# A change to a kernel

A Trainium2 kernel in raw Bass. Each change is traced through the code before it is run; then its result is given, and at the end why.

## The inputs

From the reference program:

~~~python
D_MODEL = 1024
BATCH = 1
SEQ = 512
DEPTH = 2
DEC_BATCH = 1
DEC_SEQ = 512
PAST_LEN = 128
MLA_HEADS = 8
MLA_NOPE = 64
MLA_ROPE = 32
MLA_V = 64
Q_LORA = 256
KV_LORA = 128
ROPE_THETA = 10000.0
Q_BLOCK = 128
GDN_HEADS = 8
GDN_DK = 64
GDN_DV = 64
CONV_WIDTH = 3
CHUNK = 64
D_FF = -(-8 * D_MODEL // (3 * 256)) * 256
NORM_EPS = 1e-6
MIX_WIDTH = MLA_HEADS * MLA_V + GDN_HEADS * GDN_DV
QKV_CH = GDN_HEADS * (2 * GDN_DK + GDN_DV)
IN_SPLITS = (Q_LORA, KV_LORA, MLA_ROPE, QKV_CH, GDN_HEADS * GDN_DV, 2 * GDN_HEADS, 2 * GDN_HEADS)
IN_COLS = sum(IN_SPLITS)
IN_SPLIT_POINTS = tuple(int(v) for v in np.cumsum(IN_SPLITS)[:-1])
kernel_name = "hymba_mla_gdn_bidir_encoder"
_drawn_inputs = setup_inputs
def setup_inputs(seed: int = 0) -> dict:
    key = jax.random.key(seed)
    ks = jax.random.split(key, 20)
    f32 = jnp.float32
    def w(k, shape, fan_in):
        return jax.random.normal(k, shape, f32) * (fan_in ** -0.5)
    def gain(k, shape):
        return 1.0 + 0.02 * jax.random.normal(k, shape, f32)
    dt = jnp.exp(jax.random.uniform(ks[12], (DEPTH, 2, GDN_HEADS), f32, math.log(1e-3), math.log(1e-1)))
    return {
        "x_prompt": jax.random.normal(ks[0], (BATCH, SEQ, D_MODEL), f32),
        "x_sample": jax.random.normal(ks[1], (DEC_BATCH, DEC_SEQ, D_MODEL), f32),
        "norm_attn": gain(ks[2], (DEPTH, D_MODEL)),
        "w_in": w(ks[3], (DEPTH, D_MODEL, IN_COLS), D_MODEL),
        "q_norm": gain(ks[4], (DEPTH, Q_LORA)),
        "w_q_up": w(ks[5], (DEPTH, Q_LORA, MLA_HEADS * (MLA_NOPE + MLA_ROPE)), Q_LORA),
        "kv_norm": gain(ks[6], (DEPTH, KV_LORA)),
        "w_kv_up": w(ks[7], (DEPTH, KV_LORA, MLA_HEADS * (MLA_NOPE + MLA_V)), KV_LORA),
        "conv_w": w(ks[8], (DEPTH, CONV_WIDTH, QKV_CH), CONV_WIDTH),
        "a_log": jnp.log(jax.random.uniform(ks[9], (DEPTH, 2, GDN_HEADS), f32, 1.0, 16.0)),
        "dt_bias": dt + jnp.log(-jnp.expm1(-dt)),
        "gdn_norm": gain(ks[10], (DEPTH, GDN_DV)),
        "w_out": w(ks[11], (DEPTH, MIX_WIDTH, D_MODEL), MIX_WIDTH),
        "norm_ffn": gain(ks[13], (DEPTH, D_MODEL)),
        "w_gate": w(ks[14], (DEPTH, D_MODEL, D_FF), D_MODEL),
        "w_up": w(ks[15], (DEPTH, D_MODEL, D_FF), D_MODEL),
        "w_down": w(ks[16], (DEPTH, D_FF, D_MODEL), D_FF),
        "norm_final": gain(ks[17], (D_MODEL,)),
    }
def setup_inputs(seed=0):
    import zlib
    import numpy as np
    out = dict(_drawn_inputs(seed))
    spreads = {}
    factors = {'q_norm': 8.0, 'kv_norm': 8.0, 'gdn_norm': 3.859, 'norm_ffn': 2.701, 'norm_final': 2.867}
    for name, (base, spread) in spreads.items():
        noise = np.random.default_rng([zlib.crc32(name.encode()), seed]).standard_normal(out[name].shape)
        drawn = base * np.exp(spread * noise) if base else spread * noise
        out[name] = __import__('jax').numpy.asarray(drawn.astype(out[name].dtype))
    for name, factor in factors.items():
        out[name] = (out[name] * factor).astype(out[name].dtype)
    return out
~~~

## The kernel

This version passes the check below. Parts that the changes do not touch are left out, as marked.

~~~python
from contextlib import ExitStack
import numpy as np
import concourse.bass as bass
from concourse import mybir
F32 = mybir.dt.float32
F32R = mybir.dt.float32r
ALU = mybir.AluOpType
ACT = mybir.ActivationFunctionType
AX_X = mybir.AxisListType.X
P = 128
D = 1024
KD = D // P
S = 512
NSEQ = 2
DEPTH = 2
HEADS = 8
NOPE, ROPE, DV = 64, 32, 64
QK = NOPE + ROPE
Q_LORA, KV_LORA = 256, 128
FF = 2816
NF = FF // P
EPS = 1e-6
ATT_SCALE = float(QK) ** -0.5
CH = 64
NCH = S // CH
PAIRS = HEADS // 2
SW = PAIRS * CH
BD = PAIRS * P
LEVELS = 6
DOWN_K = (8, 7, 7)
W_IN, W_Q, W_KV, W_OUT, W_GU, W_DOWN = 20, 2, 2, KD, 2 * NF, 3 * KD
B_Q = W_IN
B_KV = B_Q + W_Q
B_OUT = B_KV + W_KV
B_GU = B_OUT + W_OUT
B_DOWN = B_GU + W_GU
BLOCKS = B_DOWN + W_DOWN
BW = KD * P
T_Q = W_IN
T_KN = T_Q + HEADS
T_V = T_KN + HEADS
T_OUT = T_V + S // P
T_GU = T_OUT + KD
T_DOWN = T_GU + 2 * NF
TILES = T_DOWN + KD
L_LAT, L_Y, L_FFN, L_A = KD, KD + 3, KD + 7, 2 * KD + 7
SPLITS = L_A + NF
TMPS = L_A
N_FFN, SUMS = 1, 2
Q_FFN, SQUARES = KD, 2 * KD
PT_QLAT, PT_KVLAT, PT_MISC, PT_Q, PT_K, PT_V, PT_Z = 0, 2, 3, 4, 8, 12, 16
LAT_SQ_AT, LAT_SUM_AT = 6, 10
ROW_B = 32
C_NF, C_QN, C_KVN, C_CONV, C_DT, C_ALOG, C_GN = 0, 8, 10, 11, 47, 48, 49
NPAR = 50
def constants():
    t = np.arange(CH)
    cols, at = [], {}
    def add(name, m):
        full = np.zeros((P, m.shape[1]), np.float32)
        full[:m.shape[0]] = m
        at[name] = (sum(c.shape[1] for c in cols), m.shape[1])
        cols.append(full)
    def two(m):
        return np.kron(np.eye(2), m)
# ... lines 66 to 72 left out
    add("upto0", np.tile(le, (2, 1)))
    add("upto1", np.tile(ge, (2, 1)))
    add("eye_pair", np.tile(np.eye(CH), (2, 1)))
# ... lines 76 to 100 left out
def build(nc, xT, w_in, w_q, w_kv, w_out, w_gu, w_down, par, gains, const, out):
    _, at = constants()
    with ExitStack() as ctx:
# ... lines 104 to 106 left out
        def take(name, shape, dt=F32):
            nonlocal pos
            n = int(np.prod(shape[1:]))
            assert pos + n <= total, (name, pos + n, total)
            t = nc.alloc_sbuf_tensor_at(name, shape, dt, offset=base + 4 * pos)
            pos += (n + 7) // 8 * 8
            return t
        X = take("X", [P, NSEQ, KD, S])
# ... lines 115 to 120 left out
        C = take("C", [P, const.shape[1]])
        PAR = take("PAR", [P, NPAR])
        GAIN = take("GAIN", [P, DEPTH + 1, KD])
        NEGA = take("NEGA", [P, 1])
# ... lines 125 to 129 left out
        PRJ = take("PRJ", [P, W_IN, S])
        O = PRJ[:, 0:4, :]
# ... lines 132 to 135 left out
        LAT = take("LAT", [P, 5, S])
        pos = here
        KH = take("KH", [QK, HEADS, S])
        QH = take("QH", [QK, HEADS, S])
        V = take("V", [P, S // P, HEADS * DV])
        VS = take("VS", [P, 2, S // P, DV])
        here, pos = pos, h_at + PAIRS * S
        RT = take("RT", [P, 2, S])
        pos = here
        pos = work
        PEXP = take("PEXP", [P, 2, S])
        PT = take("PT", [P, S // P, S])
        pos = work
        GT = take("GT", [P, NCH, 16])
        G = take("G", [P, S])
# ... lines 151 to 155 left out
        gdn = []
# ... lines 157 to 179 left out
        SG = take("SG", [P, 2, S])
        def c(name, rows=slice(0, P)):
            a, n = at[name]
            return C[rows, a:a + n]
        def pairs(ap):
            return ap.rearrange("p (q t) -> p q t", q=PAIRS)
        def halves(ap):
            return ap.rearrange("p (q h t) -> p q h t", q=PAIRS, h=2)
        def twice(ap):
            return pairs(ap).unsqueeze(2).to_broadcast([P, PAIRS, 2, CH])
        def spread(ap, n, w=CH):
            return ap.unsqueeze(2).to_broadcast([P, n, w])
        def each(ap, n=PAIRS, w=CH):
            return ap.unsqueeze(1).to_broadcast([P, n, w])
        def tile_of(t, i, rows=slice(0, P)):
            return t[rows, bass.ds(i, 1), :].rearrange("p o t -> p (o t)")
        def x_tile(s, k):
            return X[:, bass.ds(s, 1), k, :].rearrange("p o t -> p (o t)")
        bank = [ctx.enter_context(nc.psum_tensor(f"bank{i}", [P, S], F32)) for i in range(8)]
        ss_bank = bank[7]
        def sem(name):
            return ctx.enter_context(nc.semaphore(name))
# ... lines 202 to 212 left out
        krope_parts, krope_ready = sem("krope_parts"), sem("krope_ready")
        qrope_parts, qrope_ready, qnope_ready = sem("qrope_parts"), sem("qrope_ready"), sem("qnope_ready")
        head_staged = sem("head_staged")
# ... lines 216 to 224 left out
        lat_sq, lat_sum, lat_ln, lat_rstd = sem("lat_sq_ready"), sem("lat_sum_ready"), sem("lat_ln"), sem("lat_rstd_ready")
        head_sq, head_sum, head_ln, head_rstd = (
            sem("head_sq_ready"), sem("head_sum_ready"), sem("head_ln"), sem("head_rstd_ready"))
        gated_step, fin_ready = sem("gated_step"), sem("fin_ready")
        idle = {str(x.engine): sem(f"idle_{i}") for i, x in enumerate((nc.tensor, nc.vector, nc.scalar, nc.gpsimd))}
        per_dir = ("staged kv_staged decay_rhs decay_psum beta_psum decay_exp cols_exp dtm db kbe_qg kk_psum "
                   "mt_at nat_psum kv masked b1_psum y_psum y_ready z_psum zt_psum t_ready tt_ready ks_psum r_ready vn_psum "
                   "vn_ready su_psum o_psum scaled state_new o_added").split()
        gs = [{n: sem(f"{n}{d}") for n in per_dir} for d in range(2)]
        B = [bank[0:3] + bank[6:7], bank[3:6] + bank[7:8]]
        def wait_x(e, it, half):
            for b in range(2):
                e.wait_ge(tile_free[b], it * (TILES // 2) + (half * (T_GU // 2) + 1))
        def wait_tile_out(e, it, t):
            e.wait_ge(tile_free[t % 2], it * (TILES // 2) + (t // 2 + 2))
        def alone(e):
            e.sem_inc(idle[str(e.engine)], 1)
        block = ctx.enter_context(nc.Block())
        @block.sync
        def _(e):
# ... lines 245 to 250 left out
            with e.Fori(0, DEPTH) as L, e.Fori(0, NSEQ) as s:
                it = L * NSEQ + s
                def load(b, slot, src, width):
                    e.wait_ge(w_lo, it * BLOCKS + (b + 1))
                    e.dma_start(Wraw[:, slot, 0:width], src).then_inc(w_loaded[slot], 16)
                def load_pair(i, b0, n, w, width):
                    for j in range(2):
                        load(i + (b0 + j), j, w[bass.ds(L * n + i + j, 1), :, :].rearrange("o p n -> p (o n)"), width)
                def loads(b0, n, w, width, first=0):
                    with e.Fori(first, n // 2) as half:
                        load_pair(half * 2, b0, n, w, width)
# ... lines 262 to 285 left out
        def _(e):
            e.wait_ge(const_loaded, 32)
            e.wait_ge(x_loaded[0], 16)
            def square(inp, q0, k):
                e.wait_ge(sq_used, q0 + (k + 1 + (k == 0)))
                alone(e)
                e.activation(sq[:, k % 2, :], inp, ACT.Square).then_inc(sq_ready, 1)
            def root(n0, n, q0, k, width):
                e.wait_ge(sq_used, q0 + (k + 2))
                e.activation(rstd[:, :], ss_bank[:, :], ACT.Ln, scale=1.0 / width, bias=c("eps"))\
                    .then_inc(ln_ready, 1)
                e.wait_ge(ln_ready, n0 + (n + 2))
                e.activation(rstd[:, :], rstd[:, :], ACT.Exp, scale=-0.5).then_inc(rstd_ready, 1)
            def split_attn(m, k):
                e.wait_ge(tmp_ready, m + (k + 1))
                e.activation(H_hi[:, k, :], tmp[:, k % 2, :], ACT.Copy).then_inc(hi_ready, 1)
# ... lines 302 to 307 left out
            with e.Fori(0, DEPTH) as L, e.Fori(0, NSEQ) as s:
                it = e.snap(L * NSEQ + s)
                n0, q0, l0, m0 = it * SUMS, it * SQUARES, it * SPLITS, it * TMPS
                b0, t0 = it * BLOCKS, it * TILES
                def split_w(b, slot, width, used):
                    e.wait_ge(w_loaded[slot], b0 * 8 + ((b - slot) * 8 + 16))
                    if used is not None:
                        e.wait_ge(used[0], used[1])
                    e.activation(Whi[:, slot, 0:width], Wraw[:, slot, 0:width], ACT.Copy).then_inc(w_hi, 1)
                def after_tile(t):
                    return tile_ready, t0 + (t + 1)
                def split_tmp(l, dst):
                    e.wait_ge(tmp_ready, m0 + (l + 1))
                    e.activation(dst, tmp[:, l % 2, :], ACT.Copy).then_inc(hi_ready, 1)
                split_w(0, 0, BW, (down_part, it * (2 * KD) + 1))
                wait_x(e, it, 0)
                split_w(1, 1, BW, None)
                for t in range(W_IN):
# ... lines 326 to 337 left out
                    elif t == LAT_SUM_AT + 1:
# ... lines 339 to 342 left out
                        e.wait_ge(lat_ln, it * 2 + 2)
                        e.activation(LAT[:, 3:5, :], LAT[:, 3:5, :], ACT.Exp, scale=-0.5).then_inc(lat_rstd, 1)
                    elif t == W_IN - 3:
                        for k in range(2):
# ... lines 347 to 349 left out
                for h in range(HEADS):
                    e.wait_ge(tile_ready, t0 + (T_Q + h + 1))
                    e.activation(QH[0:64, h, :], bank[h % 2][0:64, :], ACT.Copy).then_inc(qnope_ready, 1)
                    if h % PAIRS == PAIRS - 1:
                        split_w(B_KV + h // PAIRS, h // PAIRS, S, None)
                e.wait_ge(krope_parts, it * 3 + 3)
                e.activation(KH[64:96, :, :], RT[64:96, 0:1, :].to_broadcast([ROPE, HEADS, S]), ACT.Copy)\
                    .then_inc(krope_ready, 1)
                split_w(B_OUT, 0, BW, after_tile(T_KN + 7))
                for t in range(T_V, T_V + S // P):
                    e.wait_ge(tile_ready, t0 + (t + 1))
                    e.activation(V[:, t - T_V, :], bank[t % 2][:, :], ACT.Copy).then_inc(tile_free[t % 2], 1)
                split_w(B_OUT + 1, 1, BW, after_tile(T_V + 3))
                def outputs_high(hp):
                    e.wait_ge(pv_done[1], it * PAIRS + hp + 2)
                    alone(e)
                    e.activation(tile_of(H_hi, hp), bank[6][:, :], ACT.Copy).then_inc(yhi_ready, 1)
                def attend(hp, first):
                    for odd in range(2):
                        h4 = (it * HEADS + hp * 2 + odd) * 4
                        def evict(j):
                            e.wait_ge(pt_psum, h4 + (j + 1))
                            e.activation(PT[:, :, j * P:(j + 1) * P],
                                         bank[4 + j % 2][:, :].rearrange("p (k q) -> p k q", k=4), ACT.Copy)\
                                .then_inc(pt_ready, 1)
                        for j in range(4):
                            e.wait_ge(bias_ready, h4 + (j + 1))
                            if j >= 2:
                                e.wait_ge(pt_psum, h4 + (j - 1))
                            e.activation(PEXP[:, j % 2, :], bank[2 + j % 2][:, :], ACT.Exp, bias=stat[:, j, 1:2],
                                         scale=ATT_SCALE, accum_out=stat[:, j, 2:3]).then_inc(exp_ready, 1)
                            if j:
                                evict(j - 1)
                            if j == 1 and not odd and not first:
                                outputs_high(hp - 1)
                        evict(3)
                attend(0, True)
                with e.Fori(1, PAIRS) as hp:
                    attend(hp, False)
                outputs_high(PAIRS - 1)
                e.wait_ge(par_loaded, it * 16 + 16)
                e.wait_ge(g_zero, it + 1)
                e.activation(G2[0:16, 0, :], PRJ[0:16, PT_MISC, :], ACT.Abs, bias=PAR[0:16, C_DT:C_DT + 1])\
                    .then_inc(gate_step, 1)
                e.wait_ge(gate_step, it * 5 + 1)
                e.activation(G2[0:16, 0, :], G2[0:16, 0, :], ACT.Exp, scale=-1.0).then_inc(gate_step, 1)
                e.activation(NEGA[0:16, :], PAR[0:16, C_ALOG:C_ALOG + 1], ACT.Exp).then_inc(gate_step, 1)
                e.activation(G[32:48, :], PRJ[32:48, PT_MISC, :], ACT.Sigmoid).then_inc(gate_step, 1)
# ... lines 398 to 400 left out
                def head_norms(done, n, b0, width):
                    for t in range(n):
                        e.wait_ge(head_sum, it * 12 + (done + t + 1))
                        e.activation(RS8[:, t, :], bank[b0 + t][:, :], ACT.Ln, scale=1.0 / width, bias=c("eps"))\
                            .then_inc(head_ln, 1)
                    for t in range(0, n, 2):
                        e.wait_ge(head_ln, it * 12 + (done + t + 2))
                        e.activation(RS8[:, t:t + 2, :], RS8[:, t:t + 2, :], ACT.Exp, scale=-0.5)\
                            .then_inc(head_rstd, 1)
# ... lines 410 to 415 left out
                def chunk_of(d, n):
                    return (NCH - 1) - n if d else n
                def stage_cols(d, n):
                    for to, fr in ((4, 8), (12, 0)):
                        e.activation(gdn[d]["col"][:, to:to + 4],
                                     GT[:, bass.ds(chunk_of(d, n), 1), fr + d * 4:fr + d * 4 + 4]
                                     .rearrange("p o g -> p (o g)"), ACT.Copy).then_inc(gs[d]["staged"], 1)
                def stage_kq(d, n):
                    for i, t in enumerate((PT_K, PT_Q)):
                        e.activation(gdn[d]["kq"][:, :, i, :], PRJ[:, t:t + PAIRS, bass.ds(chunk_of(d, n) * CH, CH)],
                                     ACT.Copy)
                def stage_diagonal(d, n, nm, t):
                    for h in range(2):
                        rows = slice(h * CH, h * CH + CH)
                        cp = e.activation(halves(gdn[d][nm][:, :])[rows, :, h, :],
                                          PRJ[rows, t:t + PAIRS, bass.ds(chunk_of(d, n) * CH, CH)], ACT.Copy)
                    cp.then_inc(gs[d]["kv_staged"], 1)
                def decays(st):
                    for d in range(2):
                        g, q = gdn[d], gs[d]
                        e.wait_ge(q["decay_psum"], st + 1)
                        e.activation(g["dte"][:, :], B[d][3][:, :], ACT.Exp).then_inc(q["decay_exp"], 1)
                        e.wait_ge(q["beta_psum"], st + 1)
                        e.activation(g["col"][:, 0:4], B[d][1][:, SW:SW + 4], ACT.Exp)
                        e.activation(g["col"][:, 8:12], B[d][1][:, SW + 4:SW + 8], ACT.Exp).then_inc(q["cols_exp"], 1)
                def step(n, last):
                    st = e.snap(it * NCH + n)
                    for l in range(1, LEVELS):
                        for d in range(2):
                            g, q = gdn[d], gs[d]
                            e.wait_ge(q["y_psum"], st * 5 + l)
                            e.activation(g["ys"][:, :], B[d][0][:, :], ACT.Copy).then_inc(q["y_ready"], 1)
                        for d in range(0 if last else 2):
                            g, q = gdn[d], gs[d]
                            if l == 1:
                                e.wait_ge(q["kbe_qg"], st * 2 + 2)
                                alone(e)
                                stage_kq(d, n + 1)
                            elif l == 2:
                                stage_diagonal(d, n + 1, "kc", PT_K)
                            elif l == 4:
                                e.wait_ge(q["scaled"], st + 1)
                                alone(e)
                                stage_cols(d, n + 1)
                            elif l == 5:
                                e.wait_ge(q["zt_psum"], st * 5 + 5)
                                alone(e)
                                stage_diagonal(d, n + 1, "vc", PT_V)
                    for d in range(2):
                        g, q = gdn[d], gs[d]
                        e.wait_ge(q["vn_psum"], st + 1)
                        e.activation(g["vn"][:, :], B[d][1][:, :], ACT.Copy).then_inc(q["vn_ready"], 1)
                    if not last:
                        decays(st + 1)
# ... lines 470 to 517 left out
                def down_w(j, r):
                    b = j * 3 + (B_DOWN + r)
                    if r == 0:
                        used = down_part, it * (2 * KD) + (j * 2 + 1)
                    elif r == 1:
                        used = tile_ready, t0 + (j + T_DOWN)
                    else:
                        used = down_part, it * (2 * KD) + (j * 2 + 2)
                    return b, used
# ... lines 527 to 548 left out
        def _(e):
            e.wait_ge(const_loaded, 32)
            def low_attn(l, k):
                e.wait_ge(hi_ready, l + (k + 1))
                e.tensor_tensor(H_lo[:, k, :], tmp[:, k % 2, :], H_hi[:, k, :].bitcast(F32), ALU.subtract)\
                    .then_inc(lo_ready, 1)
            for k in range(KD):
                low_attn(0, k)
            with e.Fori(0, DEPTH) as L, e.Fori(0, NSEQ) as s:
                it = e.snap(L * NSEQ + s)
                l0, b0, t0 = it * SPLITS, it * BLOCKS, it * TILES
                def low_w(b, slot, width):
                    e.wait_ge(w_hi, b0 + (b + 1))
                    e.tensor_tensor(Wlo[:, slot, 0:width], Wraw[:, slot, 0:width],
                                    Whi[:, slot, 0:width].bitcast(F32), ALU.subtract).then_inc(w_lo, 1)
                def low_tmp(l, parity, dst, hi):
                    e.wait_ge(hi_ready, l0 + (l + 1))
                    e.tensor_tensor(dst, tmp[:, parity, :], hi.bitcast(F32), ALU.subtract).then_inc(lo_ready, 1)
# ... lines 567 to 572 left out
                for k in range(3):
                    low_tmp(L_LAT + k, (L_LAT + k) % 2, QN_lo[:, k, :], QN_hi[:, k, :])
                for j in range(2):
                    low_w(W_IN + j, j, BW)
                for b in range(2):
                    low_w(B_KV + b, b, S)
                for b in range(2):
                    low_w(B_OUT + b, b, BW)
                wait_tile_out(e, it, T_V + 2)
                wait_tile_out(e, it, T_V + 3)
                e.wait_ge(qrope_ready, it * HEADS + HEADS)
                e.wait_ge(qnope_ready, it * HEADS + HEADS)
                alone(e)
                with e.Fori(0, PAIRS) as hp:
                    for odd in range(2):
                        e.wait_ge(pv_done[odd], it * PAIRS + hp + 1)
                        alone(e)
                        e.tensor_copy(RT[0:QK, odd, :], tile_of(QH, hp * 2 + odd, slice(0, QK))).then_inc(head_staged, 1)
                        e.tensor_copy(VS[:, odd, :, :], V[:, :, bass.ds((hp * 2 + odd) * DV, DV)])\
                            .then_inc(head_staged, 1)
                e.wait_ge(ylo_ready, it * PAIRS + PAIRS + 1)
                alone(e)
                e.memset(G[0:48, :], 0.0).then_inc(g_zero, 1)
                e.wait_ge(gate_step, it * 5 + 5)
                e.wait_ge(decay_step, it * 3 + 3)
                alone(e)
                e.memset(O, 0.0).then_inc(o_zero, 1)
                for d in range(2):
                    for n in ("kc", "vc", "st"):
                        ms = e.memset(gdn[d][n][:, :], 0.0)
                    ms.then_inc(gs[d]["state_new"], 1)
                def decay_rhs(st):
                    for d in range(2):
                        g, q = gdn[d], gs[d]
                        e.wait_ge(q["staged"], st * 2 + 2)
                        e.tensor_tensor(pairs(g["rr"][:, 0:SW]), spread(g["col"][:, 12:16], PAIRS),
                                        each(c(f"upto{d}")), ALU.mult).then_inc(q["decay_rhs"], 1)
                        e.tensor_tensor(pairs(g["rr"][:, SW:]), spread(g["col"][:, 4:8], PAIRS),
                                        each(c("eye_pair")), ALU.mult).then_inc(q["decay_rhs"], 1)
                def step(n, last):
                    st = e.snap(it * NCH + n)
                    for l in range(LEVELS):
                        for d in range(2):
                            g, q = gdn[d], gs[d]
                            if l == 0:
                                e.wait_ge(q["mt_at"], st * 2 + 1)
                            elif l == 2:
                                e.wait_ge(q["tt_ready"], st * 6 + 1)
                            elif l > 2:
                                e.wait_ge(q["y_psum"], st * 5 + (l - 2))
                            join = c(f"join{d}{l}").rearrange("p (h t) -> p h t", h=2).unsqueeze(1)
                            e.tensor_tensor(halves(g["ml"][:, l % 2, :]), twice(g["mt"]),
                                            join.to_broadcast([P, PAIRS, 2, CH]), ALU.mult).then_inc(q["masked"], 1)
                    for d in range(2):
                        g, q = gdn[d], gs[d]
                        e.wait_ge(q["cols_exp"], st + 1)
                        e.wait_ge(q["state_new"], st + it + 1)
                        e.wait_ge(q["kbe_qg"], st * 2 + 2)
                        e.wait_ge(q["masked"], st * 6 + 6)
                        e.tensor_tensor(pairs(g["ssc"][:, :]), pairs(g["st"][:, :]),
                                        spread(g["col"][:, 8:12], PAIRS, P), ALU.mult).then_inc(q["scaled"], 1)
                    if not last:
                        decay_rhs(st + 1)
# ... lines 636 to 647 left out
                def gate_up(f, last):
                    for j in range(2):
                        for m in range(2):
                            if last and j:
                                low_w(B_DOWN + m, m, DOWN_K[m] * P)
                            else:
                                low_w((f + j) * 2 + (B_GU + 2 + m), m, BW)
                        a = (lambda t: t[:, f + j, :]) if last else (lambda t: tile_of(t, f + j))
                        low_tmp(f + (L_A + j), (L_A + j) % 2, a(A_lo), a(A_hi))
# ... lines 657 to 667 left out
        def _(e):
            e.wait_ge(const_loaded, 32)
            e.wait_ge(x_loaded[0], 16)
            def normalise_attn(inp, gain, n, l, k):
                e.wait_ge(rstd_ready, n + 1)
                e.wait_ge(lo_ready, l + (k + 1 + (k == 0)))
                alone(e)
                e.scalar_tensor_tensor(tmp[:, k % 2, :], inp, gain, rstd[:, :], ALU.mult, ALU.mult)\
                    .then_inc(tmp_ready, 1)
            for k in range(KD):
                normalise_attn(X[:, 0, k, :], GAIN[:, 0, k:k + 1], 0, 0, k)
            with e.Fori(0, DEPTH) as L, e.Fori(0, NSEQ) as s:
                it = e.snap(L * NSEQ + s)
                n0, l0, t0 = it * SUMS, it * SPLITS, it * TILES
                def tmp_free(l):
                    e.wait_ge(lo_ready, l0 + (l + 1 + (isinstance(l, int) and l == 0)))
                def normalise(inp, gain, n, l, scale=None):
                    if scale is None:
                        scale = rstd[:, :]
                        e.wait_ge(rstd_ready, n0 + (n + 1))
                    tmp_free(l)
                    e.scalar_tensor_tensor(tmp[:, l % 2, :], inp, gain, scale, ALU.mult, ALU.mult)\
                        .then_inc(tmp_ready, 1)
# ... lines 691 to 734 left out
                def outputs_low(hp):
                    e.wait_ge(yhi_ready, it * PAIRS + hp + 1)
                    e.tensor_tensor(tile_of(H_lo, hp), bank[6][:, :], tile_of(H_hi, hp).bitcast(F32), ALU.subtract)\
                        .then_inc(ylo_ready, 1)
                def maximum(h4, j):
                    e.wait_ge(sc_ready, h4 + (j + 1))
                    j = j % 4
                    e.tensor_reduce(stat[:, j, 0:1], bank[2 + j % 2][:, :], AX_X, ALU.max).then_inc(max_ready, 1)
                def bias(h4, j):
                    e.wait_ge(max_ready, h4 + (j + 1))
                    j = j % 4
                    e.tensor_scalar(stat[:, j, 1:2], stat[:, j, 0:1], -ATT_SCALE, None, ALU.mult)\
                        .then_inc(bias_ready, 1)
                def attend(hp, first, last):
                    for odd in range(2):
                        h4 = (it * HEADS + hp * 2 + odd) * 4
                        if first and not odd:
                            for j in range(2):
                                maximum(h4, j)
                                bias(h4, j)
                        for j in range(4):
                            e.wait_ge(exp_ready, h4 + (j + 1))
                            e.reciprocal(stat[:, j, 3:4], stat[:, j, 2:3]).then_inc(rsum_ready, 1)
                            e.wait_ge(rsum_ready, h4 + (j + 1))
                            e.tensor_scalar(PEXP[:, j % 2, :], PEXP[:, j % 2, :], stat[:, j, 3:4], None, ALU.mult)\
                                .then_inc(prob_ready, 1)
                            if j < 2 or not (last and odd):
                                maximum(h4, j + 2)
                                bias(h4, j + 2)
                            if j == 1 and not odd and not first:
                                outputs_low(hp - 1)
# ... lines 766 to 790 left out
                def decays(st):
                    for d in range(2):
                        g, q = gdn[d], gs[d]
                        e.wait_ge(q["decay_exp"], st + 1)
                        e.tensor_tensor(pairs(g["dtm"]), pairs(g["dte"][:, 0:SW]), each(c(f"upto{d}")), ALU.mult)\
                            .then_inc(q["dtm"], 1)
                    for d in range(2):
                        g, q = gdn[d], gs[d]
                        e.wait_ge(q["cols_exp"], st + 1)
                        e.wait_ge(q["dtm"], st + 1)
                        e.tensor_tensor(g["db"], g["dtm"], B[d][1][:, 0:SW], ALU.mult).then_inc(q["db"], 1)
                def step(n, last):
# ... lines 803 to 808 left out
                    for d in range(2):
# ... lines 810 to 812 left out
                        e.tensor_tensor(pairs(g["mt"]), halves(B[d][3][:, :])[:, :, 0, :], pairs(g["db"]), ALU.mult)\
                            .then_inc(q["mt_at"], 1)
                    for d in range(2):
                        g, q = gdn[d], gs[d]
                        e.tensor_tensor(pairs(g["at"][:, :]), halves(B[d][3][:, :])[:, :, 1, :], pairs(g["dtm"]), ALU.mult)\
                            .then_inc(q["mt_at"], 1)
                    for d in range(2):
                        g, q = gdn[d], gs[d]
                        e.wait_ge(q["nat_psum"], st + 1)
                        e.wait_ge(q["cols_exp"], st + 1)
                        for i, (nm, b) in enumerate((("kg", 0), ("bv", 1))):
                            e.tensor_tensor(pairs(g[nm][:, :]), pairs(B[d][b][:, :]),
                                            spread(g["col"][:, 4 * i:4 * i + 4], PAIRS, P), ALU.mult)\
                                .then_inc(q["kv"], 1)
                        e.wait_ge(q["b1_psum"], st + 1)
                        eye = each(c("eye"), PAIRS, P)
                        e.tensor_tensor(pairs(g["T"][:, :]), eye, pairs(B[d][2][:, :]), ALU.subtract)\
                            .then_inc(q["t_ready"], 1)
                        e.tensor_tensor(pairs(g["TT"][:, :]), eye, pairs(g["ml"][:, 0, :]), ALU.subtract)\
                            .then_inc(q["tt_ready"], 1)
                    for d in range(2):
                        g, q = gdn[d], gs[d]
# ... lines 835 to 838 left out
                    for l in range(1, LEVELS):
                        for d in range(2):
                            g, q = gdn[d], gs[d]
                            if l < LEVELS - 1:
                                e.wait_ge(q["z_psum"], st * 4 + l)
                                e.wait_ge(q["t_ready"], st * 5 + l)
                                e.tensor_tensor(g["T"][:, :], g["T"][:, :], B[d][1][:, :], ALU.subtract)\
                                    .then_inc(q["t_ready"], 1)
                            e.wait_ge(q["zt_psum"], st * 5 + l)
                            e.wait_ge(q["tt_ready"], st * 6 + l)
                            e.tensor_tensor(g["TT"][:, :], g["TT"][:, :], B[d][2][:, :], ALU.subtract)\
                                .then_inc(q["tt_ready"], 1)
                    for d in range(2):
                        g, q = gdn[d], gs[d]
                        e.wait_ge(q["ks_psum"], st + 1)
                        e.wait_ge(q["kv"], st * 2 + 2)
                        e.tensor_tensor(g["r"][:, :], g["bv"][:, :], B[d][0][:, :], ALU.subtract)\
                            .then_inc(q["r_ready"], 1)
                    if not last:
                        decays(st + 1)
                    for d in range(2):
                        g, q = gdn[d], gs[d]
                        e.wait_ge(q["o_psum"], st + 1)
                        e.wait_ge(q["scaled"], st + 1)
                        e.tensor_tensor(g["st"][:, :], g["ssc"][:, :], B[d][2][:, :], ALU.add)\
# ... lines 864 to 866 left out
                        oc = O[:, :, bass.ds(chunk[d] * CH, CH)]
                        e.tensor_tensor(oc, oc, pairs(B[d][0][:, 0:SW]), ALU.add).then_inc(q["o_added"], 1)
                decays(it * NCH)
                e.wait_ge(o_zero, it + 1)
# ... lines 871 to 890 left out
                def residual(t, b, k):
                    e.wait_ge(tile_ready, t0 + t + 1)
                    xt = X[:, bass.ds(s, 1), bass.ds(k, 1), :].rearrange("p o k t -> p (o k t)")
                    e.tensor_tensor(xt, xt, bank[b][:, :], ALU.add).then_inc(tile_free[b], 1)
# ... lines 895 to 928 left out
        def _(e):
            e.wait_ge(const_loaded, 32)
            def sum_squares(ones, n_idx, q_idx, k, slot, first, last):
                e.wait_ge(sq_ready, q_idx + (k + 1))
                if first:
                    e.wait_ge(ln_ready, n_idx + 1)
                e.matmul(ss_bank[:, :], ones, sq[:, slot, :], start=first, stop=last).then_inc(sq_used, 1)
            for k in range(KD):
                sum_squares(c("ones"), 0, 0, k, k % 2, k == 0, k == KD - 1)
            with e.Fori(0, DEPTH) as L, e.Fori(0, NSEQ) as s:
# ... lines 939 to 941 left out
                def bank_free(t, b):
                    e.wait_ge(tile_free[b], it * (TILES // 2) + ((t - b) // 2 + 1))
                def weights(b):
                    e.wait_ge(w_lo, b0 + (b + 3))
                def three(out_, w, a, first, last):
                    e.matmul(out_, w[0], a[0], start=first, stop=False)
                    e.matmul(out_, w[0], a[1], start=False, stop=False)
                    return e.matmul(out_, w[1], a[0], start=False, stop=last)
                def w_part(slot, a, n):
                    return Whi[:, slot, a:a + n], Wlo[:, slot, a:a + n]
                def dense(slot, b, k0=KD, split=None):
                    for k in range(KD):
                        if k >= k0:
                            e.wait_ge(lo_ready, l0 + (split + k + 3))
                        mm = three(bank[b][:, :], w_part(slot, k * P, P), (H_hi[:, k, :], H_lo[:, k, :]),
                                   k == 0, k == KD - 1)
                    return mm
                def dense_pair(i, b, t, k0=KD, split=None):
                    for j in range(2):
                        weights(i * 2 + (b + j))
                        e.wait_ge(tile_free[j], it * (TILES // 2) + (i + (t // 2 + 1)))
                        dense(j, j, KD if j else k0, split).then_inc(tile_ready, 1)
# ... lines 964 to 975 left out
                for h in range(HEADS):
# ... lines 977 to 980 left out
                    if h >= 2:
                        e.wait_ge(qnope_ready, it * HEADS + (h - 1))
                        alone(e)
                    for k in range(2):
# ... lines 985 to 988 left out
                for h in range(HEADS):
                    t = T_KN + h
                    bank_free(t, t % 2)
                    if h < 2:
                        e.wait_ge(qnope_ready, it * HEADS + (HEADS - 1 + h))
                        alone(e)
                    three(bank[t % 2][0:64, :], w_part(0, h * NOPE, NOPE), (QN_hi[:, 2, :], QN_lo[:, 2, :]),
                          True, True).then_inc(tile_ready, 1)
                weights(B_KV + 1)
                for k in range(S // P):
# ... lines 999 to 1001 left out
                    lat = [q[:, 2, k * P:(k + 1) * P] for q in (QN_hi, QN_lo)]
                    three(bank[t % 2][:, :], lat, wv, True, True).then_inc(tile_ready, 1)
                wait_tile_out(e, it, T_KN + 6)
                wait_tile_out(e, it, T_KN + 7)
                e.wait_ge(krope_ready, it + 1)
                alone(e)
                def scores(hp, odd, j, first=False):
                    h = it * HEADS + hp * 2 + odd
                    if j == 0:
                        e.wait_ge(head_staged, h * 2 + 2)
                    if not first:
                        e.wait_ge(exp_ready, h * 4 + (j - 1))
                    e.matmul(bank[2 + j % 2][:, :], RT[0:QK, odd, j * P:(j + 1) * P],
                             tile_of(KH, hp * 2 + odd, slice(0, QK)), start=True, stop=True).then_inc(sc_ready, 1)
                def attend(hp, last):
                    for odd in range(2):
                        h4 = (it * HEADS + hp * 2 + odd) * 4
                        for j in range(4):
                            if j < 2:
                                scores(hp, odd, j + 2)
                            elif j == 2 and not (last and odd):
                                scores(hp + odd, 1 - odd, 0)
                            e.wait_ge(prob_ready, h4 + (j + 1))
                            if j >= 2:
                                e.wait_ge(pt_ready, h4 + (j - 1))
                            for k in range(4):
                                mm = e.transpose(bank[4 + j % 2][:, k * P:(k + 1) * P],
                                                 PEXP[:, j % 2, k * P:(k + 1) * P], c("eye"))
                            mm.then_inc(pt_psum, 1)
                            if j == 3 and not (last and odd):
                                scores(hp + odd, 1 - odd, 1)
                        e.wait_ge(pt_ready, h4 + 4)
                        if not odd:
                            e.wait_ge(ylo_ready, it * PAIRS + hp + 1)
                            alone(e)
                        for k in range(4):
                            mm = e.matmul(bank[6][64 * odd:64 * odd + 64, :], VS[:, odd, k, :], PT[:, k, :],
                                          start=(k == 0), stop=(k == 3))
                        mm.then_inc(pv_done[odd], 1)
                for j in range(2):
                    scores(0, 0, j, first=True)
# ... lines 1043 to 1045 left out
                def head_sums(done, n, b0):
                    for t in range(n):
                        e.wait_ge(head_sq, it * 12 + (done + t + 1))
                        alone(e)
                        e.matmul(bank[b0 + t][:, :], c("ones_pair"), SQ8[:, t, :], start=True, stop=True)\
                            .then_inc(head_sum, 1)
                wait_tile_out(e, it, T_V + 2)
                wait_tile_out(e, it, T_V + 3)
                head_sums(0, 8, 0)
                e.wait_ge(head_ln, it * 12 + 8)
# ... lines 1056 to 1063 left out
                def heads(dst, lhs, rhs):
                    for p in range(PAIRS):
                        w = slice(p * P, (p + 1) * P)
                        mm = e.matmul(dst[:, w], lhs[:, w], rhs[:, w], start=True, stop=True)
                    return mm
                def turned(dst, src):
                    for p in range(PAIRS):
                        w = slice(p * P, (p + 1) * P)
                        mm = e.transpose(dst[:, w], src[:, w], c("eye"))
                    return mm
                def decays(st):
                    for d in range(2):
                        g, q = gdn[d], gs[d]
                        e.wait_ge(q["decay_rhs"], st * 2 + 2)
                        alone(e)
                        e.matmul(B[d][3][:, 0:SW], c(f"after{d}"), g["rr"][:, 0:SW], start=True, stop=True)
                        e.matmul(B[d][3][:, SW:], c("ones_pair"), g["rr"][:, 0:SW], start=True, stop=True)\
                            .then_inc(q["decay_psum"], 1)
                def betas(d):
                    g, q = gdn[d], gs[d]
                    e.matmul(B[d][1][:, SW:SW + 4], c(f"after{d}"), g["col"][:, 12:16], start=True, stop=True)
                    e.matmul(B[d][1][:, SW + 4:SW + 8], c("ones_pair"), g["col"][:, 12:16], start=True, stop=True)
                    e.matmul(B[d][1][:, 0:SW], c("ones_pair"), g["rr"][:, SW:], start=True, stop=True)\
                        .then_inc(q["beta_psum"], 1)
                def step(n, last):
# ... lines 1089 to 1096 left out
                    for d in range(2):
# ... lines 1098 to 1103 left out
                        turned(B[d][0], g["kc"])
                        turned(B[d][1], g["vc"]).then_inc(q["nat_psum"], 1)
                    for d in range(2):
                        g, q = gdn[d], gs[d]
                        e.wait_ge(q["masked"], st * 6 + 1)
                        alone(e)
                        turned(B[d][2], g["ml"][:, 0, :]).then_inc(q["b1_psum"], 1)
                    for l in range(1, LEVELS):
                        for d in range(2):
                            g, q = gdn[d], gs[d]
                            e.wait_ge(q["t_ready"], st * 5 + l)
                            e.wait_ge(q["masked"], st * 6 + (l + 1))
                            if l == 1:
                                e.wait_ge(q["kv"], st * 2 + 2)
                            alone(e)
                            heads(B[d][0][:, :], g["ml"][:, l % 2, :], g["T"]).then_inc(q["y_psum"], 1)
                        for d in range(2):
                            g, q = gdn[d], gs[d]
                            e.wait_ge(q["y_ready"], st * 5 + l)
                            e.wait_ge(q["tt_ready"], st * 6 + l)
                            alone(e)
                            if l < LEVELS - 1:
                                heads(B[d][1][:, :], g["TT"], g["ys"]).then_inc(q["z_psum"], 1)
                            heads(B[d][2][:, :], g["ys"], g["TT"]).then_inc(q["zt_psum"], 1)
                    for d in range(2):
                        g, q = gdn[d], gs[d]
                        e.wait_ge(q["state_new"], st + it + 1)
                        e.wait_ge(q["kbe_qg"], st * 2 + 2)
                        alone(e)
                        heads(B[d][0][:, :], g["kbe"], g["st"]).then_inc(q["ks_psum"], 1)
                    for d in range(2):
                        g, q = gdn[d], gs[d]
                        e.wait_ge(q["r_ready"], st + 1)
                        e.wait_ge(q["tt_ready"], st * 6 + 6)
                        alone(e)
                        heads(B[d][1][:, :], g["TT"], g["r"]).then_inc(q["vn_psum"], 1)
                    if not last:
                        for d in range(2):
                            e.wait_ge(gs[d]["mt_at"], st * 2 + 2)
                        decays(st + 1)
                    for d in range(2):
# ... lines 1145 to 1165 left out
                dense_pair(1, B_OUT, T_OUT)
                def ffn_sums(i, first=False, last=False):
                    for j in range(2):
                        sum_squares(c("ones"), n0 + N_FFN, q0, i * 2 + (Q_FFN + j), j, first and j == 0, last and j == 1)
# ... lines 1170 to 1177 left out
                def down_pair(i):
                    for j in range(2):
                        e.wait_ge(tile_free[j], it * (TILES // 2) + (i + (T_DOWN // 2 + 1)))
                        k0 = 0
                        for r, nk in enumerate(DOWN_K):
                            weights(i * 6 + (B_DOWN + 3 * j + r))
                            e.wait_ge(lo_ready, l0 + (L_A + k0 + nk + 2))
                            for k in range(nk):
                                mm = three(bank[j][:, :], w_part((3 * j + r) % 2, k * P, P),
                                           (A_hi[:, k0 + k, :], A_lo[:, k0 + k, :]), k0 + k == 0, k0 + k == NF - 1)
                            mm.then_inc(tile_ready if r == 2 else down_part, 1)
                            k0 += nk
# ... lines 1190 to 1197 left out
def blocks(w, tiles):
    depth, k, n = w.shape
    w = w.reshape(depth, k // P, P, tiles, n // tiles)
    return np.ascontiguousarray(w.transpose(0, 3, 2, 1, 4).reshape(depth * tiles, P, -1))
def kernel(**inputs):
# ... lines 1203 to 1236 left out
    args = [nc.dram_tensor(k, v.shape, mybir.dt.from_np(v.dtype), kind="ExternalInput").ap() for k, v in arrays.items()]
    args.append(nc.dram_tensor("out", (NSEQ, KD, P, S), F32, kind="ExternalOutput").ap())
# ... lines 1239 to 1243 left out
~~~

## The check

Each version is built for the chip and then run in the instruction-level simulator with its race detector on. The run must end, and the outputs must be finite and agree with the reference within bounds. A version can fail by a data race, a semaphore race, a deadlock, NaN or inf, wrong values, a read of memory that it has not written, or a refusal by the build. The simulator fills memory that was never written with NaN and refuses most reads of bytes that still belong to an earlier tile. The race detector takes semaphore waits and drains, with what follows from them, as order. Queue order serves between TensorE's matmuls and transposes, except in the row-tile case below; on another engine it does not order a compute instruction's write after an earlier compute instruction's read, whatever the distance. It also counts as data races, when nothing orders them, two engines on one PSUM bank and 32-partition quadrant, reads included; two matmuls from different row tiles of one tiling mode into one bank and quadrant; and two Pool instructions in which different Q7 cores both read or both write the same 16 partitions, the cores being counted from each operand's start partition. A wait on an engine's compute instruction covers its earlier compute instructions. Most reads of SBUF or PSUM bytes last written under another tensor's name are refused, padding included.

## Change 1, to the kernel above

~~~diff
--- before.py
+++ after.py
@@ -228,7 +228,7 @@
         gated_step, fin_ready = sem("gated_step"), sem("fin_ready")
         idle = {str(x.engine): sem(f"idle_{i}") for i, x in enumerate((nc.tensor, nc.vector, nc.scalar, nc.gpsimd))}
         per_dir = ("staged kv_staged decay_rhs decay_psum beta_psum decay_exp cols_exp dtm db kbe_qg kk_psum "
-                   "mt_at nat_psum kv masked b1_psum y_psum y_ready z_psum zt_psum t_ready tt_ready ks_psum r_ready vn_psum "
+                   "mt_at nat_psum kg_ready bv_ready masked b1_psum y_psum y_ready z_psum zt_psum t_ready tt_ready ks_psum r_ready vn_psum "
                    "vn_ready su_psum o_psum scaled state_new o_added").split()
         gs = [{n: sem(f"{n}{d}") for n in per_dir} for d in range(2)]
         B = [bank[0:3] + bank[6:7], bank[3:6] + bank[7:8]]
@@ -355,11 +355,9 @@
                 e.wait_ge(krope_parts, it * 3 + 3)
                 e.activation(KH[64:96, :, :], RT[64:96, 0:1, :].to_broadcast([ROPE, HEADS, S]), ACT.Copy)\
                     .then_inc(krope_ready, 1)
-                split_w(B_OUT, 0, BW, after_tile(T_KN + 7))
                 for t in range(T_V, T_V + S // P):
                     e.wait_ge(tile_ready, t0 + (t + 1))
                     e.activation(V[:, t - T_V, :], bank[t % 2][:, :], ACT.Copy).then_inc(tile_free[t % 2], 1)
-                split_w(B_OUT + 1, 1, BW, after_tile(T_V + 3))
                 def outputs_high(hp):
                     e.wait_ge(pv_done[1], it * PAIRS + hp + 2)
                     alone(e)
@@ -387,6 +385,8 @@
                 with e.Fori(1, PAIRS) as hp:
                     attend(hp, False)
                 outputs_high(PAIRS - 1)
+                for b in range(2):
+                    split_w(B_OUT + b, b, BW, None)
                 e.wait_ge(par_loaded, it * 16 + 16)
                 e.wait_ge(g_zero, it + 1)
                 e.activation(G2[0:16, 0, :], PRJ[0:16, PT_MISC, :], ACT.Abs, bias=PAR[0:16, C_DT:C_DT + 1])\
@@ -440,6 +440,14 @@
                         e.activation(g["col"][:, 8:12], B[d][1][:, SW + 4:SW + 8], ACT.Exp).then_inc(q["cols_exp"], 1)
                 def step(n, last):
                     st = e.snap(it * NCH + n)
+                    for d in range(2):
+                        g, q = gdn[d], gs[d]
+                        e.wait_ge(q["nat_psum"], st + 1)
+                        alone(e)
+                        for p in range(PAIRS):
+                            w = slice(p * P, (p + 1) * P)
+                            cp = e.activation(g["bv"][:, w], B[d][1][:, w], ACT.Copy, scale=g["col"][:, 4 + p:5 + p])
+                        cp.then_inc(q["bv_ready"], 1)
                     for l in range(1, LEVELS):
                         for d in range(2):
                             g, q = gdn[d], gs[d]
@@ -576,23 +584,28 @@
                     low_w(W_IN + j, j, BW)
                 for b in range(2):
                     low_w(B_KV + b, b, S)
-                for b in range(2):
-                    low_w(B_OUT + b, b, BW)
-                wait_tile_out(e, it, T_V + 2)
-                wait_tile_out(e, it, T_V + 3)
                 e.wait_ge(qrope_ready, it * HEADS + HEADS)
                 e.wait_ge(qnope_ready, it * HEADS + HEADS)
                 alone(e)
-                with e.Fori(0, PAIRS) as hp:
+                def stage_pair(hp, first):
                     for odd in range(2):
                         e.wait_ge(pv_done[odd], it * PAIRS + hp + 1)
                         alone(e)
                         e.tensor_copy(RT[0:QK, odd, :], tile_of(QH, hp * 2 + odd, slice(0, QK))).then_inc(head_staged, 1)
+                        if first and not odd:
+                            wait_tile_out(e, it, T_V + 2)
+                            wait_tile_out(e, it, T_V + 3)
+                            alone(e)
                         e.tensor_copy(VS[:, odd, :, :], V[:, :, bass.ds((hp * 2 + odd) * DV, DV)])\
                             .then_inc(head_staged, 1)
+                stage_pair(0, True)
+                with e.Fori(1, PAIRS) as hp:
+                    stage_pair(hp, False)
                 e.wait_ge(ylo_ready, it * PAIRS + PAIRS + 1)
                 alone(e)
                 e.memset(G[0:48, :], 0.0).then_inc(g_zero, 1)
+                for b in range(2):
+                    low_w(B_OUT + b, b, BW)
                 e.wait_ge(gate_step, it * 5 + 5)
                 e.wait_ge(decay_step, it * 3 + 3)
                 alone(e)
@@ -820,10 +833,8 @@
                         g, q = gdn[d], gs[d]
                         e.wait_ge(q["nat_psum"], st + 1)
                         e.wait_ge(q["cols_exp"], st + 1)
-                        for i, (nm, b) in enumerate((("kg", 0), ("bv", 1))):
-                            e.tensor_tensor(pairs(g[nm][:, :]), pairs(B[d][b][:, :]),
-                                            spread(g["col"][:, 4 * i:4 * i + 4], PAIRS, P), ALU.mult)\
-                                .then_inc(q["kv"], 1)
+                        e.tensor_tensor(pairs(g["kg"][:, :]), pairs(B[d][0][:, :]),
+                                        spread(g["col"][:, 0:4], PAIRS, P), ALU.mult).then_inc(q["kg_ready"], 1)
                         e.wait_ge(q["b1_psum"], st + 1)
                         eye = each(c("eye"), PAIRS, P)
                         e.tensor_tensor(pairs(g["T"][:, :]), eye, pairs(B[d][2][:, :]), ALU.subtract)\
@@ -851,7 +862,7 @@
                     for d in range(2):
                         g, q = gdn[d], gs[d]
                         e.wait_ge(q["ks_psum"], st + 1)
-                        e.wait_ge(q["kv"], st * 2 + 2)
+                        e.wait_ge(q["bv_ready"], st + 1)
                         e.tensor_tensor(g["r"][:, :], g["bv"][:, :], B[d][0][:, :], ALU.subtract)\
                             .then_inc(q["r_ready"], 1)
                     if not last:
@@ -1008,7 +1019,7 @@
                 def scores(hp, odd, j, first=False):
                     h = it * HEADS + hp * 2 + odd
                     if j == 0:
-                        e.wait_ge(head_staged, h * 2 + 2)
+                        e.wait_ge(head_staged, h * 2 + 1)
                     if not first:
                         e.wait_ge(exp_ready, h * 4 + (j - 1))
                     e.matmul(bank[2 + j % 2][:, :], RT[0:QK, odd, j * P:(j + 1) * P],
@@ -1031,6 +1042,7 @@
                             if j == 3 and not (last and odd):
                                 scores(hp + odd, 1 - odd, 1)
                         e.wait_ge(pt_ready, h4 + 4)
+                        e.wait_ge(head_staged, (it * HEADS + hp * 2 + odd) * 2 + 2)
                         if not odd:
                             e.wait_ge(ylo_ready, it * PAIRS + hp + 1)
                             alone(e)
@@ -1114,13 +1126,15 @@
                             e.wait_ge(q["t_ready"], st * 5 + l)
                             e.wait_ge(q["masked"], st * 6 + (l + 1))
                             if l == 1:
-                                e.wait_ge(q["kv"], st * 2 + 2)
+                                e.wait_ge(q["kg_ready"], st + 1)
                             alone(e)
                             heads(B[d][0][:, :], g["ml"][:, l % 2, :], g["T"]).then_inc(q["y_psum"], 1)
                         for d in range(2):
                             g, q = gdn[d], gs[d]
                             e.wait_ge(q["y_ready"], st * 5 + l)
                             e.wait_ge(q["tt_ready"], st * 6 + l)
+                            if l == 1:
+                                e.wait_ge(q["bv_ready"], st + 1)
                             alone(e)
                             if l < LEVELS - 1:
                                 heads(B[d][1][:, :], g["TT"], g["ys"]).then_inc(q["z_psum"], 1)
~~~

### Trace

1. The diff, hunk by hunk.
 - Semaphores: per-direction `kv` becomes `kg_ready` and `bv_ready`.
 - ACT, before attention: `split_w(B_OUT, 0, ...)` and `split_w(B_OUT + 1, 1, ...)` are removed, with their waits on tiles T_KN+7 and T_V+3.
 - ACT, after `outputs_high(PAIRS - 1)`: both splits return with `used=None`. They touch Wraw, Whi, `w_loaded`, `w_hi`.
 - ACT `step`: four copies per direction from bank `B[d][1]` to `bv`, scaled by `col[4+p]`, then `bv_ready`.
 - Pool: `low_w(B_OUT + b)` moves behind the `g_zero` memset. The two `wait_tile_out` calls move behind the first RT copy. The staging loop is peeled into `stage_pair`.
 - DVE: only `kg` is multiplied, incrementing `kg_ready`; the `r` subtraction waits on `bv_ready`.
 - PE: scores wait on `head_staged` h*2+1; PV waits on h*2+2; the l==1 waits become `kg_ready` for Y and `bv_ready` for Z.

2. Does the late B_OUT split overwrite Whi while PE still reads it? The readers are the T_KN matmuls (slot 0) and the T_V matmuls (slot 1). ACT's `outputs_high(3)` waits `pv_done[1]` for the last pair, a PE instruction issued after them all. A wait on an engine's compute instruction covers its earlier compute instructions, so Whi is free. Pool's Wlo writes follow through `w_hi`.

3. Can the late low parts stall the loads? The load of block B_OUT waits w_lo at it*BLOCKS+B_OUT+1. PE's `weights(b)` waits b+3 for block b itself, so the count carries two extra, and B_OUT+1 means blocks through B_OUT-2 are lowered. B_OUT and B_OUT+1 therefore need only B_KV's low parts, which still come before attention. Block B_OUT+2 waits until after attention, and its user is the output projection. ACT's splits come before its waits on `par_loaded` and `g_zero`, and Pool's memset comes before its `low_w`, so neither waits on the other in a circle. The sync program's lines 262 to 285 are left out, so a transfer queued behind the B_OUT+2 load cannot be excluded, but no printed line in attention consumes one.

4. Scores with h*2+1: for h=0 the wait is 1, which is the RT copy of head 0. For h=1 it is 3, for h=7 it is 15, each the RT copy of that head, since Pool increments RT then VS per head. PV waits 2, 4, ..., 16, the VS copy. Each count matches its producer. Pool's next copy into the same `odd` slot waits on `pv_done[odd]`, which covers that slot's scores as well as its VS reads. These close.

5. `bv` on ACT. The scale `col[:, 4+p]` is a [P, 1] pointer operand, and PSUM to SBUF is a legal ACTIVATE. Is `col[4:8]` complete? ACT stages it with `staged`; Pool's `decay_rhs` waits `staged` st*2+2, PE waits `decay_rhs`, and a later PE instruction gives `nat_psum`, which ACT waits on. The chain closes. The old `bv` was read by DVE before `r_ready`, and PE waited `r_ready` before the later matmuls that lead to the next `nat_psum`, so the rewrite is ordered.

6. Banks in that step: ACT reads `B[d][1]` while DVE reads `B[d][0]` for `kg` and `B[d][2]` for T, three different banks. The next PE write to `B[d][1]` is Z at l==1, now behind `bv_ready` st+1. Y into `B[d][0]` is behind `kg_ready`. Whether `bv` shares bytes with another array is set in lines 157 to 179, which are left out.

7. The peeled staging removes Pool waits before the first RT copy. Who else uses RT? ACT reads it:
 `e.activation(KH[64:96, :, :], RT[64:96, 0:1, :].to_broadcast([ROPE, HEADS, S]), ACT.Copy)`
and increments `krope_ready`. Pool then writes `RT[0:QK, odd, :]`, which for odd=0 is rows 0 to 95 of slot 0. Rows 64 to 95 are exactly what ACT reads. What makes Pool's write follow ACT's read?

8. In the code before the change, Pool did `low_w(B_OUT)` first, waiting w_hi for B_OUT. ACT produced that after the KH copy. It also waited `wait_tile_out(T_V + 2)` and `(T_V + 3)`, whose increments are ACT's V evictions, after the KH copy too. Both orders stood ahead of the first RT copy.

9. In the new code, for it=0, Pool's last waits before that copy are:
 - w_hi for B_KV+1. ACT issues that split inside the head loop at h=7, just before `e.wait_ge(krope_parts, ...)` and the KH copy. It does not cover the KH copy.
 - `qrope_ready` 8, which the head rotations give.
 - `qnope_ready` 8, from ACT's QH copy of h=7, issued before the B_KV+1 split. It does not cover the KH copy.
 - `pv_done[0]` at it*4+0+1 = 1. No PV of this iteration can have run, since scores need this very staging. The value is a starting count for it=0, and for it=1 (value 5) it is the last even head's PV of the iteration before.
 - `alone(e)`, which only increments Pool's own idle semaphore.
No printed wait on `krope_ready` exists in Pool; the printed one is in PE, before scores, and orders nothing on Pool. The new `wait_tile_out` pair sits between the RT copy and the VS copy, too late for RT.

10. Could `qrope_ready` carry the order through a hidden `krope_ready` wait in the rotation code (lines 691 to 734)? The KH copy comes after ACT's h=7 copy, so the rotations of the early heads cannot depend on it: PE reuses two banks, and later heads need earlier ones evicted. Only a wait at the last heads could do it, and no rotation has a visible reason for it, because the finished K rotation must stay intact in RT slot 0 until ACT reads it. The lines are left out, so this stays a small residue.

11. Timing of the pair: after the B_KV+1 split, ACT starts a copy of 8*512 = 4096 elements per partition, about 3.4 µs at the rate of one element per cycle that the Trainium skill's ScalarE page gives. Pool lowers a 512-wide block and, once `qrope_ready` is met, writes the same RT rows. Overlap is plausible, and even without overlap nothing orders the write after the read. If the write wins, KH receives queries for keys, but the race is reported by order alone.

12. The VS copy itself: V's evictions are ordered by the moved waits. The peeled odd=1 RT copy runs after them, so it is ordered as well. The exposed access is only the odd=0 copy at hp=0, once per iteration.

13. Weighing: the weight move, staging counts and `bv` move close on the printed lines. Pool's first write of RT slot 0 has lost both waits that placed it after ACT's read of `RT[64:96, 0:1, :]`, and no printed wait replaces them. The forecast is a data race in the first iteration, ahead of any wrong value; the residue is an unseen wait in the rotation code.

Verdict before the run: it fails with a data race (chance of passing: 8 in 100).

### Result

The version failed with a data race.

~~~text
RaceCondition: Single-core race (core 0)
WRITE(RT_71) without proper synchronization with prior op READ(RT_71) which is Activation instruction #77, but this WRITE is only synchronized with Activation instructions through #76.
Prior Instruction I-772 : ACT Activation wait:S[krope_parts]>=R[Activation_tmp_769] out=[dt.float32@KH_67_set+262144:[[4096, 32], [1, 4096]]] in=[dt.float32@RT_71_set+65536:[[1024, 32], [0, 8], [1, 512]], 0, 1, 0] func=ActivationFunctionType.Copy  update:S[krope_ready]++1
Current Instruction I-1969 :  PL TensorCopy out=[dt.float32@RT_71_set:[[1024, 96], [1, 512]]] in=[dt.float32@QH_68_set:[[4096, 96], [1, 512]]]  update:S[head_staged]++1
~~~

## Why change 1 failed

Another version passed the same check. Against the failing version:

~~~diff
--- before.py
+++ after.py
@@ -586,6 +586,7 @@
                     low_w(B_KV + b, b, S)
                 e.wait_ge(qrope_ready, it * HEADS + HEADS)
                 e.wait_ge(qnope_ready, it * HEADS + HEADS)
+                e.wait_ge(krope_ready, it + 1)
                 alone(e)
                 def stage_pair(hp, first):
                     for odd in range(2):
~~~

Pool's first staging copy, `e.tensor_copy(RT[0:QK, odd, :], ...)`, with `odd` 0 and `QK` 96, writes rows 0 to 95 of `RT` slot 0. ACT's `e.activation(KH[64:96, :, :], RT[64:96, 0:1, :].to_broadcast([ROPE, HEADS, S]), ACT.Copy)` reads rows 64 to 95 of that slot.

In the passing kernel, two things Pool did earlier stood behind that read: `low_w(B_OUT + b, b, BW)`, whose `w_hi` ACT raised after the `KH` copy, and `wait_tile_out` on T_V+2 and T_V+3, raised by ACT's later `V` evictions. The change moved the first past attention and the second behind the copy.

What remained was `w_hi` for `B_KV + 1`, issued by ACT immediately before the `KH` copy. That matches the message: the read is Activation #77 and Pool is synchronised only through #76. The deciding rule, that only semaphore waits and drains order engines, is the check's.

`e.wait_ge(krope_ready, it + 1)` cures it: ACT increments once per iteration, upon the `KH` copy itself.

A chip would be exposed too: the Trainium skill's architecture page has engines running in parallel, synchronised only through semaphores, and calls unsynced access a real hazard. Queries could then replace the rotated keys in `KH`; not run.

The trace in hindsight. The forecast was right. Steps 7 to 9 decided it: step 7 found the shared rows 64 to 95, step 8 the two lost orders, step 9 that the `w_hi` of B_KV+1 stops just before the `KH` copy, exactly the message's #76 against #77. The result settles step 10's doubt: no wait hidden in the rotation code carried `krope_ready`. Step 6's doubt, whether `bv` shares bytes with another array, and step 3's hidden transfers rest on left-out lines; the passing version keeps both moves. The starting count of `pv_done` in step 9 is also inferred from left-out lines.

To carry over. When a change moves or delays a wait or a block, list every earlier read on the awaited engine that the old wait covered, and find for each overwritten buffer the wait that now stands behind that read.
